# A change to a kernel

A Trainium2 kernel in Tile. Each change is traced through the code before it is run; then its result is given, and at the end why.

## The inputs

From the reference program:

~~~python
D_MODEL = 1024
BATCH = 1
SEQ = 1024
DEPTH = 1
DEC_BATCH = 8
DEC_SEQ = 16
PAST_LEN = 1024
CHUNK = 64
Q_BLOCK = 128
HG_HEADS = 4
HG_DK = 128
HG_DV = 128
MLA_HEADS = 4
MLA_NOPE = 128
MLA_ROPE = 64
MLA_V = 128
Q_LORA = 384
KV_LORA = 256
ROPE_THETA = 10000.0
MLA_SCALE = (MLA_NOPE + MLA_ROPE) ** -0.5
MIX_WIDTH = HG_HEADS * HG_DV + MLA_HEADS * MLA_V
IN_WIDTH = 2 * HG_HEADS * HG_DK + 2 * HG_HEADS * HG_DV + Q_LORA + KV_LORA + MLA_ROPE
D_FF = 2816
CONV_W = 3
EPS = 1e-6
kernel_name = 'hymba_hgrn2_mla_convglu_adaln_stream_step'
_drawn_inputs = setup_inputs
def setup_inputs(seed: int = 0) -> dict:
    key = jax.random.key(seed)
    ks = jax.random.split(key, 26)
    D = D_MODEL
    L = DEPTH
    def nrm(k, shape, scale):
        return jax.random.normal(k, shape, jnp.float32) * scale
    return {
        'x_prompt': nrm(ks[0], (BATCH, SEQ, D), 1.0),
        'x_sample': nrm(ks[1], (DEC_BATCH, DEC_SEQ, D), 1.0),
        'c_prompt': nrm(ks[2], (BATCH, D), 1.0),
        'c_sample': nrm(ks[3], (DEC_BATCH, D), 1.0),
        'cache_kv_latent': nrm(ks[4], (L, DEC_BATCH, PAST_LEN, KV_LORA), 1.0),
        'cache_k_rope': nrm(ks[5], (L, DEC_BATCH, PAST_LEN, MLA_ROPE), 1.0),
        'state_hgrn': nrm(ks[6], (L, DEC_BATCH, HG_HEADS, HG_DK, HG_DV), 0.5),
        'state_ffn_conv': nrm(ks[7], (L, DEC_BATCH, CONV_W - 1, D_FF), 1.0),
        'w_ada': nrm(ks[8], (L, D, 6 * D), 0.5 * D ** -0.5),
        'b_ada': nrm(ks[9], (L, 6 * D), 0.01),
        'norm_mix_gain': 1.0 + nrm(ks[10], (L, D), 0.02),
        'w_in': nrm(ks[11], (L, D, IN_WIDTH), D ** -0.5),
        'hg_lb_logits': nrm(ks[12], (L + 1, HG_HEADS * HG_DK), 0.1),
        'hg_norm_gain': 1.0 + nrm(ks[13], (L, HG_DV), 0.02),
        'mla_q_norm_gain': 1.0 + nrm(ks[14], (L, Q_LORA), 0.02),
        'mla_kv_norm_gain': 1.0 + nrm(ks[15], (L, KV_LORA), 0.02),
        'w_uq': nrm(ks[16], (L, Q_LORA, MLA_HEADS * (MLA_NOPE + MLA_ROPE)), Q_LORA ** -0.5),
        'w_uk': nrm(ks[17], (L, KV_LORA, MLA_HEADS, MLA_NOPE), KV_LORA ** -0.5),
        'w_uv': nrm(ks[18], (L, KV_LORA, MLA_HEADS, MLA_V), KV_LORA ** -0.5),
        'w_out': nrm(ks[19], (L, MIX_WIDTH, D), MIX_WIDTH ** -0.5),
        'norm_ffn_gain': 1.0 + nrm(ks[20], (L, D), 0.02),
        'w_up': nrm(ks[21], (L, D, 2 * D_FF), D ** -0.5),
        'conv_w': nrm(ks[22], (L, CONV_W, D_FF), CONV_W ** -0.5),
        'conv_b': nrm(ks[23], (L, D_FF), 0.01),
        'w_down': nrm(ks[24], (L, D_FF, D), D_FF ** -0.5),
        'final_norm_gain': 1.0 + nrm(ks[25], (D,), 0.02),
    }
def setup_inputs(seed=0):
    import zlib
    import numpy as np
    out = dict(_drawn_inputs(seed))
    spreads = {}
    factors = {'cache_kv_latent': 5.074,
     'cache_k_rope': 8.0,
     'norm_mix_gain': 2.996,
     'hg_norm_gain': 8.0,
     'mla_q_norm_gain': 8.0,
     'mla_kv_norm_gain': 3.011,
     'w_uq': 2.827,
     'w_uk': 3.138,
     'norm_ffn_gain': 8.876,
     'conv_b': 37.322,
     'final_norm_gain': 7.757}
    for name, (base, spread) in spreads.items():
        noise = np.random.default_rng([zlib.crc32(name.encode()), seed]).standard_normal(out[name].shape)
        drawn = base * np.exp(spread * noise) if base else spread * noise
        out[name] = __import__('jax').numpy.asarray(drawn.astype(out[name].dtype))
    for name, factor in factors.items():
        out[name] = (out[name] * factor).astype(out[name].dtype)
    return out
~~~

## The kernel

This version passes the check below. Parts that the changes do not touch are left out, as marked.

~~~python
import math
from contextlib import ExitStack
from itertools import chain
import numpy as np
import concourse.bacc as bacc
import concourse.bass as bass
import concourse.tile as tile
from concourse import mybir
from concourse.bass_utils import run_bass_kernel_spmd
F32 = mybir.dt.float32
F32R = mybir.dt.float32r
U8 = mybir.dt.uint8
# ... lines 13 to 15 left out
P = 128
DM = 1024
SEQ = 1024
NB = 8
DS = 16
NSMP = NB * DS
T = SEQ + NSMP
PAST = 1024
HH = 4
QL = 384
KVL = 256
ROPE = 64
DFF = 2816
NFF = DFF // P
EPS = 1e-6
SCALE = (128 + 64) ** -0.5
HSCALE = 128 ** -0.5
KT = DM // P
# ... lines 34 to 39 stand in the diff
SH1, SC1, G1, SH2, SC2, G2 = range(6)
ADA_BLOCKS = (
    [((SC1, i), (SH1, i)) for i in range(8)]
    + [((G1, 2 * i), (G1, 2 * i + 1)) for i in range(4)]
    + [((SC2, i), (SH2, i)) for i in range(8)]
    + [((G2, 2 * i), (G2, 2 * i + 1)) for i in range(4)]
)
V_BADA = 0
V_GMIX = 48
V_GFFN = 56
V_GFIN = 64
V_QG = 72
V_KVG = 75
V_HGG = 77
V_LB = 78
# ... lines 55 to 60 stand in the diff
    s = np.arange(P) % 32
    t = np.arange(32)
    for i, h in enumerate(LEVELS):
        if h == 0:
            ok = s[:, None] == t[None, :]
        else:
            ok = (
                (s[:, None] // (2 * h) == t[None, :] // (2 * h))
                & ((s[:, None] // h) % 2 == 0)
                & ((t[None, :] // h) % 2 == 1)
            )
        m[:, i] = ok
    return m
def _rope_tables():
    half = ROPE // 2
    inv = (10000.0 ** (-np.arange(half) / half)).astype(np.float32)
    pos = np.concatenate([np.arange(SEQ), np.tile(PAST + np.arange(DS), NB)]).astype(np.float32)
    ang = (pos[None, :] * inv[:, None]).astype(np.float32)
    cos = np.cos(ang.astype(np.float64)).astype(np.float32)
    sin = np.sin(ang.astype(np.float64)).astype(np.float32)
    return np.tile(cos, (4, 1)), np.concatenate([-sin, sin, -sin, sin], 0)
def layout(i):
# ... lines 83 to 85 left out
    x = np.concatenate([g["x_prompt"].reshape(SEQ, DM), g["x_sample"].reshape(NSMP, DM)], 0)
    r = {"x": c(x.T.reshape(KT, P, T))}
    cc = np.zeros((32, DM), f)
    cc[0] = g["c_prompt"][0]
    cc[1:9] = g["c_sample"]
    r["c"] = c(cc.T.reshape(KT, P, 32).transpose(1, 0, 2))
    wa = g["w_ada"][0].reshape(KT, P, 6, KT, P)
    r["w_ada"] = c(np.stack([
        np.concatenate([wa[:, :, m, j].transpose(1, 0, 2) for m, j in b], -1) for b in ADA_BLOCKS
    ]))
    w = g["w_in"][0]
    def unit(a):
        return a.reshape(a.shape[0] // P, P, a.shape[1]).transpose(1, 0, 2)
    def cols(a, o, n=P):
        return unit(a[:, o:o + n])
    kp = w[:, 2688:2752]
    r["w_in"] = c(np.stack(
        [cols(w, o + P * h) for h in range(HH) for o in (512, 1536, 0)]
        + [cols(w, 2048 + P * j) for j in range(5)]
        + [unit(np.concatenate([kp, kp], 1))]
    ))
    r["w_hi"] = c(np.stack([cols(w, 1024 + 256 * p, 256) for p in range(2)]))
# ... lines 108 to 116 left out
    r["lat"] = c(lat.reshape(NB, 8, P, KVL).transpose(0, 2, 1, 3))
    r["latT"] = c(lat.reshape(NB, PAST, 2, P).transpose(0, 3, 2, 1))
    r["kpeT"] = c(g["cache_k_rope"][0].transpose(0, 2, 1).reshape(NB // 2, P, PAST))
    r["st_h"] = c(g["state_hgrn"][0].transpose(1, 2, 0, 3))
    r["st_c"] = c(g["state_ffn_conv"][0].reshape(NB, 2, NFF, P).transpose(3, 2, 0, 1))
    wo = g["w_out"][0]
    r["w_out"] = c(np.stack([cols(wo, P * d) for d in range(KT)]))
    wu = g["w_up"][0]
    r["w_up"] = c(np.stack([np.stack([cols(wu, P * j), cols(wu, DFF + P * j)]) for j in range(NFF)]))
    r["w_down"] = c(g["w_down"][0].reshape(NFF, P, DM))
    def ch(a):
        return a.reshape(-1, P).T
# ... lines 129 to 137 left out
    blk = np.arange(P)[:, None] // DS
    bm = np.concatenate([blk % 4 == np.arange(4), blk % 2 == np.arange(2)], 1).astype(f)
    r["cst"] = c(np.concatenate([np.eye(P, dtype=f), np.ones((P, P), f), sel, bm], 1))
# ... lines 141 to 144 left out
OUTS = {
    "y": (KT, P, T),
    "lat_o": (2, P, T),
    "kpe_o": (ROPE, T),
    "sp_o": (HH, P, P),
    "ss_o": (HH, P, NB, P),
    "cv_o": (P, NFF, 9, 2),
}
def unlayout(o):
    y = o["y"].reshape(DM, T).T
    lat = o["lat_o"].reshape(KVL, T).T
    kpe = o["kpe_o"].T
    cv = o["cv_o"].transpose(2, 3, 1, 0).reshape(9, 2, DFF)
    c = np.ascontiguousarray
    return (
        c(y[:SEQ]).reshape(1, SEQ, DM),
        c(y[SEQ:]).reshape(NB, DS, DM),
        c(lat[:SEQ]).reshape(1, 1, SEQ, KVL),
        c(kpe[:SEQ]).reshape(1, 1, SEQ, ROPE),
        c(o["sp_o"]).reshape(1, 1, HH, P, P),
        c(cv[:1]).reshape(1, 1, 2, DFF),
        c(lat[SEQ:]).reshape(1, NB, DS, KVL),
        c(kpe[SEQ:]).reshape(1, NB, DS, ROPE),
        c(o["ss_o"].transpose(2, 0, 1, 3)).reshape(1, NB, HH, P, P),
        c(cv[1:]).reshape(1, NB, 2, DFF),
    )
class Layer:
    def __init__(self, tc, I, O, ctx):
# ... lines 173 to 183 stand in the diff
        return f"{s}{self.n}"
    def u(self, shape=(P, T), dt=F32, s="u"):
        return self.up.tile(list(shape), dt, tag="u", bufs=24, name=self.name(s))
    def b(self, shape=(P, T), dt=F32, s="b"):
        return self.up.tile(list(shape), dt, tag="b", bufs=12, name=self.name(s))
    def s(self, shape, dt=F32):
        return self.up.tile(list(shape), dt, tag="s", bufs=6, name=self.name("s"))
    def t(self, n=1, k="t"):
# ... lines 192 to 197 stand in the diff
        for _ in range(n):
            self.advance(self.bg)
        for _ in range(2):
            self.advance(self.slow)
    def advance(self, gens):
        for g in list(gens):
            if next(g, self) is self:
                gens.remove(g)
    def drain(self, gens=None):
        while gens or (gens is None and self.bg):
            self.advance(gens or self.bg)
    def wload(self, src, shape, eng=None, new=None):
        nc = self.nc
        w = new or self.w
        raw, hi, lo = w(shape), w(shape, F32R), w(shape, F32R)
        nc.sync.dma_start(raw, src)
        if eng == "both":
            with self.tc.high_priority():
                nc.scalar.copy(hi, raw)
                nc.vector.tensor_sub(lo[:, :7], raw[:, :7], hi[:, :7].bitcast(F32))
                nc.gpsimd.tensor_sub(lo[:, 7:], raw[:, 7:], hi[:, 7:].bitcast(F32))
            return hi, lo
# ... lines 220 to 227 stand in the diff
    def mm3(self, out, w, x, start, stop):
        mm = self.nc.tensor.matmul
        mm(out, lhsT=w[0], rhs=x[0], start=start, stop=False)
        mm(out, lhsT=w[0], rhs=x[1], start=False, stop=False)
        mm(out, lhsT=w[1], rhs=x[0], start=False, stop=stop)
    def rstd(self, r, v, l):
        nc = self.nc
        nc.scalar.activation(l, v, AF.Ln)
        nc.scalar.activation(r, l, AF.Exp, scale=-0.5)
        nc.vector.tensor_mul(l, r, r)
        nc.vector.scalar_tensor_tensor(l, v, -0.5, l, op0=ALU.mult, op1=ALU.mult)
        nc.vector.scalar_tensor_tensor(r, l, 1.5, r, op0=ALU.add, op1=ALU.mult)
    def ms(self, v, sq, n, tag="bg"):
        nc = self.nc
        w = sq.shape[-1]
        for o in range(0, w, 512):
            m = min(512, w - o)
            p = self.ps(tag)
            nc.tensor.matmul(p[:, :m], lhsT=self.ones, rhs=sq[:, o:o + m], start=True, stop=True)
            nc.vector.tensor_scalar(v[:, o:o + m], p[:, :m], 1.0 / n, EPS, op0=ALU.mult, op1=ALU.add)
    def explog(self):
        self.tc.keep_in_program_order(self.nc.scalar.preload_act_table_set("natural_log_exp_and_others"))
    def constants(self):
        nc, I = self.nc, self.I
        self.vec = self.const([P, NV])
        cst = self.const([P, 2 * P + 24])
        self.ident, self.ones = cst[:, :P], cst[:, P:2 * P]
        self.sel, self.of4, self.of2 = cst[:, 2 * P:2 * P + 18], cst[:, 2 * P + 18:2 * P + 22], cst[:, 2 * P + 22:]
        self.msk = self.const([P, len(LEVELS), 32], U8)
        self.mod = self.const([P, 6, KT, 9])
        self.sc = [self.const([P, KT, 32]) for _ in range(2)]
        self.explog()
# ... lines 260 to 262 left out
        nc.vector.tensor_copy(self.ones_r, one.to_broadcast([P, P]))
        self.ct = self.s([P, KT, 32])
        nc.sync.dma_start(self.ct, I["c"])
        self.xs = [self.b(s="x") for _ in range(KT)]
        for kt in range(KT):
            nc.sync.dma_start(self.xs[kt][:, :TG], I["x"][kt, :, :TG])
            if kt == 2:
                nc.sync.dma_start(cst, I["cst"])
        nc.sync.dma_start(self.vec, I["vecs"])
    def prepare(self):
        nc, I = self.nc, self.I
# ... lines 274 to 276 left out
        nc.scalar.activation(sg, self.ct[:, :, :9], AF.Exp, scale=-1.0)
# ... lines 278 to 281 left out
        V = self.vec
        nc.vector.tensor_scalar_add(V[:, V_BADA + 8 * SC1:V_BADA + 8 * SC1 + 8], V[:, V_BADA + 8 * SC1:V_BADA + 8 * SC1 + 8], 1.0)
        nc.vector.tensor_scalar_add(V[:, V_BADA + 8 * SC2:V_BADA + 8 * SC2 + 8], V[:, V_BADA + 8 * SC2:V_BADA + 8 * SC2 + 8], 1.0)
        nc.vector.tensor_scalar_mul(V[:, V_QG:V_QG + 3], V[:, V_QG:V_QG + 3], SCALE)
        a, b = V[:, V_LB:V_LB + 4], V[:, V_LB + 4:V_LB + 8]
# ... lines 287 to 301 left out
    def ada_load(self, b, new=None):
# ... lines 303 to 313 left out
    def ada_out(self, part, bs):
# ... lines 315 to 319 left out
        res = self.ps("bg")
        for j in range(2):
            nc.tensor.matmul(res[:, 9 * n * j:9 * n * (j + 1)], lhsT=sb[:, P * j:P * j + P], rhs=self.sel[:, :9 * n], start=True, stop=True)
        for q, b in enumerate(bs):
            for j, (m, i) in enumerate(ADA_BLOCKS[b]):
                bias = self.vec[:, V_BADA + 8 * m + i:V_BADA + 8 * m + i + 1]
# ... lines 326 to 334 left out
        part = self.ps("bg")
# ... lines 336 to 343 left out
                part = part or self.ps("bg")
                self.ada_mm(part, self.sc[i], w, i == 0, i == 1)
            yield from self.ada_out(part, (b, b + 1))
    def smod(self, m, i):
        return self.mod[:, m, i, 1:9].unsqueeze(2).to_broadcast([P, NB, DS])
    def modulate(self, t, kt, sc, sh, lo, hi):
        nc = self.nc
        n = min(hi, SEQ) - lo
        if n > 0:
            nc.scalar.activation(t[:, :n], t[:, :n], AF.Identity, bias=self.mod[:, sh, kt, 0:1], scale=self.mod[:, sc, kt, 0:1])
        if hi > SEQ:
            v = t[:, n:].rearrange("p (b t) -> p b t", t=DS)
            nc.vector.tensor_mul(v, v, self.smod(sc, kt))
            nc.vector.tensor_add(v, v, self.smod(sh, kt))
    def front(self):
        nc, I = self.nc, self.I
        cs = [slice(TG * g, TG * g + TG) for g in range(NTG)]
        xs = self.xs
        h = self.h = [(self.u(dt=F32R, s="hh"), self.u(dt=F32R, s="hl")) for _ in range(KT)]
        r = {}
        def load(g):
            for kt in range(KT):
                nc.sync.dma_start(xs[kt][:, cs[g]], I["x"][kt, :, cs[g]])
        def weight(src, shape, new):
            raw, hi, lo = [f(shape, t) for f, t in zip(new, (F32, F32R, F32R))]
# ... lines 369 to 375 left out
        def stats(g):
            c = cs[g]
            p = self.ps("bg")
            l = self.s([P, TG])
            for kt in range(KT):
                if g == 0:
                    sq = l if kt == KT - 1 else self.s([P, TG])
# ... lines 383 to 397 left out
        def prep(kt, g):
# ... lines 399 to 410 left out
        W, wa = [], []
# ... lines 412 to 439 left out
            banks += [self.ps("mm") for _ in range(4)] + [self.ps("bg") for _ in range(2)]
# ... lines 441 to 475 left out
        outs = [self.u(s="po") for _ in range(3)]
        vs = [self.u([P, NT, P], s="v") for _ in range(2)]
# ... lines 478 to 490 left out
            b = [self.ps("mm") for _ in range(3)]
# ... lines 492 to 504 left out
                p = self.ps("mm")
# ... lines 506 to 509 left out
    def fill(self):
        while self.queue and len(self.ahead) < 2:
            self.ahead.append(self.wload(*self.queue.pop(0)))
    def next_weight(self):
        self.fill()
        w = self.ahead.pop(0)
        self.fill()
        return w
    def unit(self, j, scale=None, steps=4, new=None):
# ... lines 519 to 533 left out
    def vpair(self, pr, steps=3):
        nc = self.nc
        ws = [self.next_weight() for _ in range(2)]
        vs = [self.u([P, NT, P], s="v") for _ in range(2)]
# ... lines 538 to 549 left out
    def hgrn(self, hd, hf, hg, hq, v):
        nc, I = self.nc, self.I
        s0 = self.b([P, NB, P], s="s0")
        nc.sync.dma_start(s0, I["st_h"][hd])
        f, gate = self.b(s="f"), self.b(s="gate")
# ... lines 555 to 569 left out
        for li, h in enumerate(LEVELS + (32,)):
# ... lines 571 to 573 left out
            else:
                X = self.b(s="X")
# ... lines 576 to 593 left out
            pb = self.ps("bg")
# ... lines 595 to 608 left out
            pv = pb[:, :32 * nt].rearrange("p (j t) -> p j t", t=32)
# ... lines 610 to 616 left out
        X = self.b([P, 8, 2, 64], s="X")
# ... lines 618 to 630 left out
        pb = self.ps("bg")
# ... lines 632 to 642 left out
            pb = self.ps("bg")
# ... lines 644 to 649 left out
            pb = self.ps("bg")
# ... lines 651 to 664 left out
        pu = [self.ps("bg") for _ in range(2)]
# ... lines 666 to 672 left out
        pb = self.ps("bg")
# ... lines 674 to 680 left out
        ot, sq = self.b(s="ot"), self.b(s="sq")
# ... lines 682 to 684 left out
            pb = self.ps("bg")
# ... lines 686 to 701 left out
            p = self.ps("bg")[:, :TG]
# ... lines 703 to 710 left out
    def phase_b(self):
        self.mix = [self.dp.tile([P, T], F32, name=self.name("mix")) for _ in range(8)]
        vs = [None] * HH
        units = [(self.I["w_in"][j], [P, KT, P]) for j in range(18)]
        pair = [(self.I["w_hi"][1, :, 4 * i:4 * i + 4], [P, 4, 256]) for i in range(2)]
        self.queue = units[3:9] + pair + units[9:18]
        self.ahead = []
        for hd in range(HH):
            if hd == 0:
                (hf, hg, hq), vs[:2] = self.front()
            else:
                hf, hg, hq = self.unit(3 * hd), self.unit(3 * hd + 1), self.unit(3 * hd + 2, HSCALE)
            if hd == 2:
                vs[2:] = self.vpair(1)
            self.drain()
# ... lines 726 to 728 left out
    def normed(self, tiles, g, n):
        nc, V = self.nc, self.vec
        acc, sq = self.b(s="acc"), self.b(s="sq")
# ... lines 732 to 801 left out
    def mla_in(self):
        nc, I, V = self.nc, self.I, self.vec
        cq = [self.unit(12 + j, steps=3) for j in range(3)]
        lat = []
        self.drain()
# ... lines 807 to 809 left out
        self.cos, self.sin = self.b(s="cos"), self.b(s="sin")
# ... lines 811 to 813 left out
        lat.append(self.unit(15, steps=2, new=self.b))
        lat.append(self.unit(16, steps=2, new=self.b))
        self.drain()
        self.bg.append(self.latent_kv(lat))
        kp = self.unit(17, steps=2)
        self.drain()
# ... lines 820 to 823 left out
        order = (4, 0, 1, 2, 3, 5)
        wq = {}
        for n, u in enumerate(order):
            if n % 2 == 0:
                pr = order[n:n + 2]
                raw, hi, lo = self.w([P, 2, 3, P]), self.w([P, 2, 3, P], F32R), self.w([P, 2, 3, P], F32R)
# ... lines 830 to 835 left out
            if n == 3:
                self.wuk, self.wuv = [], []
                for a, m in ((self.wuk, "w_uk"), (self.wuv, "w_uv")):
                    raw, hi, lo = self.w([P, 2, 512]), self.u([P, 2, 512], F32R), self.u([P, 2, 512], F32R)
# ... lines 840 to 847 left out
            else:
                new = self.u if u == 4 else self.b
                raw = new(s="qr")
# ... lines 851 to 867 left out
    def keys(self, pr):
        nc = self.nc
        K = []
# ... lines 871 to 882 left out
        V = []
# ... lines 884 to 898 left out
        for p, _ in pieces:
# ... lines 900 to 916 left out
    def scores(self, h, pj, K):
        nc, mm = self.nc, self.nc.tensor.matmul
# ... lines 919 to 921 left out
        for i in (2 * pj, 2 * pj + 1):
# ... lines 923 to 927 left out
            pieces = []
# ... lines 929 to 942 left out
    def weights_t(self, pj, Ps):
# ... lines 944 to 946 left out
        for k in range(0, nk, 2):
            pb = self.ps("bg")
            last = k == nk - 2
# ... lines 950 to 962 left out
        po = self.ps("bg")
# ... lines 964 to 975 left out
    def sample_mla(self):
        nc, I, mm = self.nc, self.I, self.nc.tensor.matmul
# ... lines 978 to 981 left out
            p = self.ps("bg")
# ... lines 983 to 987 left out
        p = self.ps("bg")
# ... lines 989 to 991 left out
        for pr in range(NB // 2):
            bs = (2 * pr, 2 * pr + 1)
# ... lines 994 to 1021 left out
            new = self.s([P, DS])
            pb = self.ps("bg")
# ... lines 1024 to 1027 left out
                ps.append(self.ps("bg"))
# ... lines 1029 to 1037 left out
            for o in range(2):
                nc.scalar.activation(pt[:, 512 * o:512 * o + 512], ps[o], AF.Exp, bias=mx[0], accum_out=ls[o])
            for j, b in enumerate(bs):
                r = slice(64 * j, 64 * j + 64)
                nc.scalar.activation(pt[r, PAST + DS * b:PAST + DS * b + DS], new[r], AF.Exp, bias=mx[0][r], accum_out=ls[2][r])
# ... lines 1043 to 1050 left out
            for o in range(0, NT, 4):
                m = min(4, NT - o)
                pb = self.ps("bg")
                for j in range(m):
                    with self.tc.high_priority():
                        nc.tensor.transpose(pb[:, P * j:P * j + P], pt[:, P * (o + j):P * (o + j) + P], self.ident)
                nc.scalar.copy(PT[:, o:o + m], pb[:, :P * m].rearrange("p (j t) -> p j t", t=P))
            yield
            po = self.ps("bg")
            for k in range(NT):
                for j in range(2):
                    rhs = ln if k == 8 else ln_[j][k // 4][:, k % 4]
                    mm(po[64 * j:64 * j + 64, :KVL], lhsT=PT[:, k, 64 * j:64 * j + 64], rhs=rhs, start=k == 0, stop=k == NT - 1, tile_position=(0, 64 * j))
# ... lines 1064 to 1066 left out
            pb = self.ps("bg")
            for c in range(2):
                nc.tensor.transpose(pb[:, P * c:P * c + P], ol[:, P * c:P * c + P], self.ident)
            for j, b in enumerate(bs):
                for c in range(2):
                    nc.scalar.copy(ql[:, c, b], pb[:, P * c + 64 * j:P * c + 64 * j + 64].rearrange("p (h t) -> p h t", t=DS))
            yield
        wv = self.u([P, 2, 512], s="wv")
        nc.sync.dma_start(wv, I["w_uv"])
        pb = self.ps("bg")
        for h in range(HH):
            for c in range(2):
                mm(pb[:, P * h:P * h + P], lhsT=wv[:, c, P * h:P * h + P], rhs=ql[:, c, :, h], start=c == 0, stop=c == 1)
        os_ = self.u([P, HH, P], s="os")
        nc.scalar.copy(os_, pb.rearrange("p (h t) -> p h t", t=P))
        for h in range(HH):
            nc.scalar.dma_start(self.mix[4 + h][:, SEQ:], os_[:, h])
        yield
    def phase_c(self):
        nc = self.nc
        self.mla_in()
        soft, turned = None, None
        for pr in range(2):
            K, V = self.keys(pr)
            if pr == 1:
                self.bg.append(self.sample_mla())
            for i in range(2):
                h = 2 * pr + i
                for pj in range(4):
                    Ps = self.scores(h, pj, K[i])
                    if turned:
                        self.values(*turned)
                    turned = soft and (soft[0], soft[1], self.weights_t(soft[1], soft[2]), soft[3])
# ... lines 1100 to 1133 stand in the diff
        if first:
            nc.scalar.activation(acc, x, AF.Square)
        else:
# ... lines 1137 to 1300 stand in the diff
        for i, a in enumerate(parts):
            nc.tensor.matmul(p, lhsT=self.ones, rhs=a, start=i == 0, stop=i == len(parts) - 1)
        nc.vector.tensor_scalar(v, p, 1.0 / DM, EPS, op0=ALU.mult, op1=ALU.add)
        yield
# ... lines 1305 to 1315 stand in the diff
def body(tc, I, O):
    with ExitStack() as ctx:
        L = Layer(tc, I, O, ctx)
        L.constants()
        L.phase_b()
        L.phase_c()
        L.phase_d()
        L.ffn()
def kernel(**inputs):
    arrays = layout(inputs)
    nc = bacc.Bacc("TRN2", target_bir_lowering=False, num_devices=1)
    I = {k: nc.dram_tensor(f"in_{k}", a.shape, mybir.dt.from_np(a.dtype), kind="ExternalInput").ap() for k, a in arrays.items()}
    O = {k: nc.dram_tensor(f"out_{k}", list(s), F32, kind="ExternalOutput").ap() for k, s in OUTS.items()}
    with tile.TileContext(nc) as tc:
        body(tc, I, O)
    r = run_bass_kernel_spmd(nc, [{f"in_{k}": a for k, a in arrays.items()}], core_ids=[0])
    return unlayout({k: r.results[0][f"out_{k}"] for k in OUTS})
~~~

## The check

Each version is built for the chip and then run in the instruction-level simulator with its race detector on. The run must end, and the outputs must be finite and agree with the reference within bounds. A version can fail by a data race, a semaphore race, a deadlock, NaN or inf, wrong values, a read of memory that it has not written, or a refusal by the build. The simulator fills memory that was never written with NaN and refuses most reads of bytes that still belong to an earlier tile. Tile gives a tile its slot at its first write; tiles of one tag take their slots in the order in which the code first writes them, while other ready work may be reordered; a deadlock over slots is found when the kernel is built. The race detector takes semaphore waits and drains, with what follows from them, as order. Queue order serves between TensorE's matmuls and transposes, except in the row-tile case below; on another engine it does not order a compute instruction's write after an earlier compute instruction's read, whatever the distance. It also counts as data races, when nothing orders them, two engines on one PSUM bank and 32-partition quadrant, reads included; two matmuls from different row tiles of one tiling mode into one bank and quadrant; and two Pool instructions in which different Q7 cores both read or both write the same 16 partitions, the cores being counted from each operand's start partition. A wait on an engine's compute instruction covers its earlier compute instructions. Most reads of SBUF or PSUM bytes last written under another tensor's name are refused, padding included.

## Change 1, to the kernel above

~~~diff
--- before.py
+++ after.py
@@ -34,6 +34,7 @@
 TG = 384
 NTG = 3
 NT = T // P
+HALF = T // 4
 EXT = 2 + SEQ + NB * (DS + 2)
 CV = EXT - 2
 NEG = -3.0e38
@@ -55,6 +56,7 @@
 V_CW = 86
 V_CB = 152
 NV = 174
+FB11, FB22, FB21, FT1, FT2, FT3, FT4 = range(7)
 LEVELS = (0, 1, 2, 4, 8, 16)
 def _masks():
     m = np.zeros((P, len(LEVELS), 32), np.float32)
@@ -173,11 +175,12 @@
         self.tc, self.nc, self.I, self.O = tc, tc.nc, I, O
         e = ctx.enter_context
         self.cp = e(tc.tile_pool(name="cp", bufs=1))
+        self.pp = e(tc.tile_pool(name="pp", bufs=1, space=bass.MemoryType.PSUM))
+        self.dp = e(tc.tile_pool(name="dp", bufs=1, space=bass.MemoryType.DRAM))
         self.wp = e(tc.tile_pool(name="wp", bufs=1))
         self.up = e(tc.tile_pool(name="up", bufs=1))
-        self.pp = e(tc.tile_pool(name="pp", bufs=1, space=bass.MemoryType.PSUM))
-        self.dp = e(tc.tile_pool(name="dp", bufs=1, space=bass.MemoryType.DRAM))
         self.n = 0
+        self.slabs = {}
         self.bg, self.slow = [], []
     def name(self, s):
         self.n += 1
@@ -192,6 +195,24 @@
         return self.up.tile([P, n], F32, tag="t", bufs=12, name=self.name(k))
     def ps(self, tag="mm"):
         return self.pp.tile([P, 512], F32, tag=tag, bufs=4, name=self.name(tag))
+    def w(self, shape, dt=F32):
+        return self.wp.tile(list(shape), dt, tag="w", bufs=7, name=self.name("w"))
+    def slab(self, kind, i, dt):
+        if (kind, i, dt) not in self.slabs:
+            self.slabs.pop((kind, i, F32 if dt == F32R else F32R), None)
+            n = self.name(kind)
+            if kind == "W":
+                t = self.wp.tile([P, DM], dt, tag="w", bufs=7, name=n)
+            else:
+                t = self.up.tile([P, T if kind == "U" else EXT], dt, tag=kind.lower(), bufs=24 if kind == "U" else 12, name=n)
+            self.slabs[kind, i, dt] = t
+        return self.slabs[kind, i, dt]
+    def U(self, i, n=T):
+        return self.slab("U", i, F32R)[:, :n]
+    def B(self, i, n=T, dt=F32):
+        return self.slab("B", i, dt)[:, :n]
+    def W(self, i, dt=F32R, n=DM):
+        return self.slab("W", i, dt)[:, :n]
     def const(self, shape, dt=F32):
         return self.cp.tile(list(shape), dt, name=self.name("c"))
     def step(self, n):
@@ -220,8 +241,6 @@
         nc.scalar.copy(hi, raw)
         (eng or nc.gpsimd).tensor_sub(lo, raw, hi.bitcast(F32))
         return hi, lo
-    def w(self, shape, dt=F32):
-        return self.wp.tile(list(shape), dt, tag="w", bufs=7, name=self.name("w"))
     def split(self, hi, lo, raw):
         self.nc.scalar.copy(hi, raw)
         self.nc.vector.tensor_sub(lo, raw, hi.bitcast(F32))
@@ -1100,34 +1119,9 @@
                     soft = (h, pj, Ps, V)
                     self.step(2)
         self.values(*turned)
-        self.queue = [(self.I["w_out"][d], [P, KT, P], "both") for d in range(KT)] * NTG
-        self.queue += [(self.I["w_up"][j, i], [P, KT, P], nc.vector) for j, i in ((0, 0), (1, 0), (0, 1))]
-        self.fill()
+        self.queue, self.ahead, self.n_out = list(range(KT)) * 2, [], 0
+        self.out_weights()
         self.values(soft[0], soft[1], self.weights_t(soft[1], soft[2]), soft[3])
-    def mixed(self, g, ms, new=None):
-        nc = self.nc
-        for k in range(0, KT, 3):
-            n = min(3, KT - k)
-            raw, hi, lo = (new or self.u)([P, 3, TG], s="mr"), self.u([P, 3, TG], F32R, s="mh"), self.u([P, 3, TG], F32R, s="ml")
-            for i in range(n):
-                nc.sync.dma_start(raw[:, i], self.mix[k + i][:, TG * g:TG * g + TG])
-            self.split(hi[:, :n], lo[:, :n], raw[:, :n])
-            ms += [(hi[:, i], lo[:, i]) for i in range(n)]
-            yield
-    def proj_out(self, g, ms, steps=2):
-        nc = self.nc
-        c = slice(TG * g, TG * g + TG)
-        acc = self.s([P, TG])
-        for d in range(KT):
-            nc.sync.dma_start(self.x2[d][:, c], self.I["x"][d, :, c])
-            w = self.next_weight()
-            p = self.ps()
-            for k in range(KT):
-                self.mm3(p[:, :TG], (w[0][:, k], w[1][:, k]), ms[k], k == 0, k == KT - 1)
-            self.residual(self.x2[d], p, d, c, G1)
-            self.sumsq(acc, self.x2[d][:, c], d == 0, nc.vector)
-            self.step(steps)
-        return acc
     def sumsq(self, acc, x, first, eng=None):
         nc = self.nc
         eng = eng or nc.gpsimd
@@ -1137,164 +1131,321 @@
             sq = self.s([P, TG])
             nc.scalar.activation(sq, x, AF.Square)
             eng.tensor_add(acc, acc, sq)
-    def norm2(self, g, acc):
-        nc = self.nc
-        c = slice(TG * g, TG * g + TG)
-        r, v = self.s([P, TG]), self.s([P, TG])
-        self.ms(v, acc, DM)
+    def out_weights(self):
+        nc = self.nc
+        while self.queue and len(self.ahead) < 2:
+            i = self.n_out % 2
+            self.n_out += 1
+            raw, hi, lo = [a.rearrange("p (k n) -> p k n", n=P) for a in (self.W(5 + i, F32), self.W(2 * i), self.W(2 * i + 1))]
+            nc.sync.dma_start(raw, self.I["w_out"][self.queue.pop(0)])
+            with self.tc.high_priority():
+                nc.scalar.copy(hi, raw)
+                nc.vector.tensor_sub(lo[:, :7], raw[:, :7], hi[:, :7].bitcast(F32))
+                nc.gpsimd.tensor_sub(lo[:, 7:], raw[:, 7:], hi[:, 7:].bitcast(F32))
+            self.ahead.append((hi, lo))
+    def mixed(self, hf, ms):
+        nc = self.nc
+        n = 2 * HALF
+        for k in range(0, KT, 2):
+            raw, hi, lo = self.u([P, 2, n], s="mr"), self.u([P, 2, n], F32R, s="mh"), self.u([P, 2, n], F32R, s="ml")
+            for i in range(2):
+                nc.sync.dma_start(raw[:, i], self.mix[k + i][:, n * hf:n * hf + n])
+            self.split(hi, lo, raw)
+            ms += [(hi[:, i], lo[:, i]) for i in range(2)]
+            yield
+    def x2_slab(self, hf, k):
+        return self.B(4 + k).rearrange("p (two n) -> p two n", two=2)
+    def proj_out(self, hf, ms, steps):
+        nc = self.nc
+        n = 2 * HALF
+        base = n * hf
+        st = self.B(10).rearrange("p (two n) -> p two n", two=2) if hf == 0 else self.u([P, 2, n], s="st")
+        acc, sq = st[:, 0], st[:, 1]
+        for d in range(KT):
+            x2 = self.x2_slab(hf, d % 4)[:, d // 4]
+            nc.sync.dma_start(x2, self.I["x"][d, :, base:base + n])
+            self.out_weights()
+            w = self.ahead.pop(0)
+            self.out_weights()
+            for c in (slice(0, HALF), slice(HALF, n)):
+                p = self.ps()
+                for k in range(KT):
+                    self.mm3(p[:, :HALF], (w[0][:, k], w[1][:, k]), [a[:, c] for a in ms[k]], k == 0, k == KT - 1)
+                self.residual(x2[:, c], p, d, base + c.start, G1)
+                self.step(steps)
+            nc.scalar.dma_start(self.x2d[d][:, base:base + n], x2)
+            nc.scalar.activation(sq if d else acc, x2, AF.Square)
+            if d:
+                nc.vector.tensor_add(acc, acc, sq)
+        return acc
+    def form_slabs(self, hf):
+        if hf == 0:
+            s = [self.U(i) for i in range(14)]
+        else:
+            s = [self.U(i) for i in range(14, 20)] + [self.B(i, T, F32R) for i in range(4, 8)] + [self.U(i) for i in range(20, 24)]
+        s = [a.rearrange("p (k n) -> p k n", n=HALF) for a in s]
+        order = (FB11, FB21, FB22, FT1, FT2, FT4, FT3)
+        return {f: (s[2 * i], s[2 * i + 1]) for i, f in enumerate(order)}
+    def norm2(self, hf, acc, forms):
+        nc = self.nc
+        n = 2 * HALF
+        base = n * hf
+        rv = self.B(11).rearrange("p (two n) -> p two n", two=2) if hf == 0 else self.u([P, 2, n], s="rv")
+        r, v = rv[:, 0], rv[:, 1]
+        for i in range(2):
+            c = slice(HALF * i, HALF * i + HALF)
+            p = self.ps("bg")[:, :HALF]
+            nc.tensor.matmul(p, lhsT=self.ones, rhs=acc[:, c], start=True, stop=True)
+            nc.vector.tensor_scalar(v[:, c], p, 1.0 / DM, EPS, op0=ALU.mult, op1=ALU.add)
         yield
         self.rstd(r, v, acc)
         yield
-        for d in range(KT):
+        forms.update(self.form_slabs(hf))
+        if hf == 0:
+            bs = [self.B(i).rearrange("p (k n) -> p k n", n=HALF) for i in range(4)]
+        else:
+            bs = [self.B(2).rearrange("p (k n) -> p k n", n=HALF)] + [self.u([P, 4, HALF], s="nb") for _ in range(3)]
+        b12, b11, b22, b21 = bs
+        for k in range(4):
+            x = self.x2_slab(hf, k)
+            nc.vector.tensor_mul(x, x, r.unsqueeze(1).to_broadcast([P, 2, n]))
+            for i, outs in enumerate(((b12, b11), (b22, b21))):
+                d = k + 4 * i
+                for c, o in enumerate(outs):
+                    lo = base + HALF * c
+                    m = max(0, min(HALF, SEQ - lo))
+                    nc.scalar.activation(o[:, k, :m], x[:, i, HALF * c:HALF * c + m], AF.Identity, bias=self.mod[:, SH2, d, 0:1], scale=self.mod[:, SC2, d, 0:1])
+                    if m < HALF:
+                        y, z = [a.rearrange("p (b t) -> p b t", t=DS) for a in (x[:, i, HALF * c + m:HALF * c + HALF], o[:, k, m:])]
+                        nc.vector.tensor_mul(z, y, self.smod(SC2, d))
+                        nc.vector.tensor_add(z, z, self.smod(SH2, d))
             yield
-            t = self.s([P, TG])
-            with self.tc.high_priority():
-                nc.gpsimd.tensor_mul(t, self.x2[d][:, c], r)
-            self.modulate(t, d, SC2, SH2, TG * g, TG * g + TG)
-            self.split(self.h2[d][0][:, c], self.h2[d][1][:, c], t)
+        def split(f, x):
+            self.split(*forms[f], x)
+        split(FB11, b11)
+        yield
+        split(FB21, b21)
+        yield
+        nc.vector.tensor_sub(b11, b12, b11)
+        split(FB22, b22)
+        yield
+        nc.vector.tensor_sub(b12, b22, b12)
+        nc.vector.tensor_sub(b22, b22, b11)
+        split(FT1, b11)
+        yield
+        split(FT2, b22)
+        nc.vector.tensor_sub(b21, b21, b22)
+        yield
+        split(FT4, b21)
+        yield
+        split(FT3, b12)
+        yield
+    def residual(self, x2, p, d, lo, m):
+        nc = self.nc
+        n = x2.shape[-1]
+        k = min(n, SEQ - lo)
+        nc.vector.scalar_tensor_tensor(x2[:, :k], p[:, :k], self.mod[:, m, d, 0:1], x2[:, :k], op0=ALU.mult, op1=ALU.add)
+        if k < n:
+            t = self.tmp()
+            nc.vector.tensor_mul(t.rearrange("p (b t) -> p b t", t=DS), p[:, k:n].rearrange("p (b t) -> p b t", t=DS), self.smod(m, d))
+            nc.vector.tensor_add(x2[:, k:], x2[:, k:], t)
     def phase_d(self):
-        self.x2 = [self.b(s="x2") for _ in range(KT)]
-        self.h2 = [(self.u(dt=F32R, s="h2h"), self.u(dt=F32R, s="h2l")) for _ in range(KT)]
-        ms0, ms1, ms2 = [], [], []
+        self.x2d = [self.dp.tile([P, T], F32, name=self.name("x2d")) for _ in range(KT)]
+        self.forms = {}, {}
+        ms0, ms1 = [], []
         self.drain([self.mixed(0, ms0)])
-        acc0 = self.proj_out(0, ms0)
-        self.drain([self.mixed(1, ms1)])
-        def second():
-            n = self.norm2(0, acc0)
+        self.bg = [chain(*self.bg, self.mixed(1, ms1))]
+        acc0 = self.proj_out(0, ms0, 2)
+        self.drain()
+        self.drain(self.slow) if self.slow else None
+        self.bg.append(self.norm2(0, acc0, self.forms[0]))
+        acc1 = self.proj_out(1, ms1, 1)
+        self.drain()
+        self.prep = self.prepare_up(0)
+        self.pieces = [next(self.prep) for _ in range(7)]
+        self.drain([self.norm2(1, acc1, self.forms[1])])
+    def prepare_up(self, j):
+        nc, I = self.nc, self.I
+        a, v = [self.B(i, DM).rearrange("p (k n) -> p k n", n=P) for i in (10, 11)]
+        nc.sync.dma_start(a, I["w_up"][j, 0])
+        nc.sync.dma_start(v, I["w_up"][j, 1])
+        yield
+        def form(i, x):
+            t = self.W(i).rearrange("p (two k n) -> p two k n", two=2, n=P)
+            self.split(t[:, 0], t[:, 1], x)
+            return t[:, 0], t[:, 1]
+        hi, lo = [self.W(i).rearrange("p (k n) -> p k n", n=P) for i in (0, 1)]
+        self.split(hi, lo, a)
+        yield [(hi[:, :4], lo[:, :4]), (hi[:, 4:], lo[:, 4:])]
+        s1 = self.slab("B", 9, F32)[:, T // 2:T // 2 + 512].rearrange("p (k n) -> p k n", n=P)
+        nc.vector.tensor_add(s1, v[:, :4], v[:, 4:])
+        nc.vector.tensor_sub(v[:, :4], a[:, :4], v[:, :4])
+        nc.vector.tensor_sub(a[:, :4], s1, a[:, :4])
+        yield form(2, a[:, :4])
+        yield form(3, s1)
+        yield form(4, v[:, :4])
+        yield form(5, v[:, 4:])
+        nc.vector.tensor_sub(a[:, 4:], a[:, 4:], a[:, :4])
+        yield form(6, a[:, 4:])
+    def tmp(self):
+        return self.s([P, P])
+    def ffn(self):
+        nc = self.nc
+        self.gd = [self.dp.tile([P, T], F32, name=self.name("gd")) for _ in range(NFF)]
+        sin, sout = [self.s([P, NFF, NB, 2]) for _ in range(2)]
+        tail = self.s([P, NFF, 2])
+        nc.sync.dma_start(sin, self.I["st_c"])
+        for j in range(NFF):
+            self.up_pair(j, sin, sout, tail)
+        nc.scalar.dma_start(self.O["cv_o"][:, :, :NB], sout)
+        nc.scalar.dma_start(self.O["cv_o"][:, :, NB], tail)
+        self.down()
+    def up_pair(self, j, sin, sout, tail):
+        nc, V = self.nc, self.vec
+        e = self.slab("B", (1, 3)[j % 2], F32)
+        c, v = self.slab("B", 2, F32), self.B(0)
+        nc.gpsimd.memset(e[:, :2], 0.0)
+        nc.gpsimd.tensor_copy(self.seqs(e, 2)[:, :, :2], sin[:, j])
+        (_, (a11, a12), s2, s1, s3, a22, s4) = self.pieces
+        nxt = self.prepare_up(j + 1) if j + 1 < NFF else iter(())
+        self.pieces = [next(nxt, None)]
+        X, Y, W = {}, {}, {}
+        p1, u3 = [self.slab("B", i, F32)[:, :T // 2].rearrange("p (h n) -> p h n", h=2) for i in (8, 9)]
+        u2 = self.slab("B", 8, F32)[:, T // 2:T].rearrange("p (h n) -> p h n", h=2)
+        def mult(acc, w, f, h, start, stop):
+            hi, lo = self.forms[h][f]
+            out = acc[h][:, :HALF]
+            for k in range(4):
+                for i, (l, x) in enumerate(((w[0], hi), (w[0], lo), (w[1], hi))):
+                    nc.tensor.matmul(out, lhsT=l[:, k], rhs=x[:, k], start=start and k == 0 and i == 0, stop=stop and k == 3 and i == 2, skip_group_check=True)
+        def snap(t, h):
+            nc.scalar.copy(t[:, h], X[h][:, :HALF])
+        def put_a(s, acc, h, i):
+            lo = 2 * HALF * h + HALF * i
+            hi = min(lo + HALF, SEQ)
+            nc.vector.tensor_add(e[:, 2 + lo:2 + hi], s[:, h, :hi - lo], acc[h][:, :hi - lo])
+            if hi - lo < HALF:
+                x, y = [q.rearrange("p (b t) -> p b t", t=DS) for q in (s[:, h, hi - lo:], acc[h][:, hi - lo:HALF])]
+                nc.vector.tensor_add(self.seqs(e, 2)[:, :, 2:], x, y)
+        def do_p1(h):
+            X[h] = self.ps("mm")
+            mult(X, a11, FB11, h, True, True)
+            snap(p1, h)
+        def do_p2(h):
+            Y[h] = self.ps("bg")
+            mult(Y, a12, FB21, h, True, True)
+            put_a(p1, Y, h, 1)
+        def do_p6(h):
+            mult(X, s2, FT2, h, False, True)
+            snap(u2, h)
+        def do_p5(h):
+            W[h] = self.ps("bg")
+            mult(W, s1, FT1, h, True, True)
+        def do_p7(h):
+            mult(X, s3, FT3, h, False, True)
+            snap(u3, h)
+            o = 2 * HALF * h
+            nc.vector.tensor_add(v[:, o:o + HALF], u3[:, h], W[h][:, :HALF])
+        def do_p4(h):
+            mult(X, a22, FT4, h, False, True)
+            o = 2 * HALF * h + HALF
+            nc.scalar.copy(v[:, o:o + HALF], X[h][:, :HALF])
+        def do_p3(h):
+            mult(W, s4, FB22, h, False, True)
+            put_a(u2, W, h, 0)
+        steps = (do_p1, do_p2, do_p6, do_p5, do_p7, do_p4, do_p3)
+        def more():
+            self.pieces.append(next(nxt, None))
+        if j in (0, NFF - 1):
+            for h in range(2):
+                for f in steps:
+                    f(h)
             for _ in range(5):
-                yield next(n)
-            yield from self.mixed(2, ms2, self.b)
-            yield from n
-        self.bg = [chain(*self.bg, second())]
-        acc1 = self.proj_out(1, ms1, 2)
+                more()
+        else:
+            for i, f in enumerate(steps):
+                for h in range(2):
+                    f(h)
+                if i >= 2:
+                    more()
+        nc.gpsimd.tensor_copy(sout[:, j], e[:, SEQ:SEQ + 18 * 8].rearrange("p (n c) -> p n c", c=18)[:, :, :2])
+        nc.gpsimd.tensor_copy(tail[:, j], e[:, EXT - 2:])
+        w = [V[:, V_CW + NFF * i + j:V_CW + NFF * i + j + 1] for i in range(3)]
+        nc.scalar.activation(c[:, :CV], e[:, :CV], AF.Identity, bias=V[:, V_CB + j:V_CB + j + 1], scale=w[0])
+        for i in (1, 2):
+            nc.vector.scalar_tensor_tensor(c[:, :CV], e[:, i:i + CV], w[i], c[:, :CV], op0=ALU.mult, op1=ALU.add)
+        nc.scalar.activation(c[:, :CV], c[:, :CV], AF.Gelu)
+        nc.vector.tensor_mul(v[:, :SEQ], v[:, :SEQ], c[:, :SEQ])
+        vs = v[:, SEQ:].rearrange("p (b t) -> p b t", t=DS)
+        nc.vector.tensor_mul(vs, vs, self.seqs(c, 2)[:, :, :DS])
+        nc.scalar.dma_start(self.gd[j], v)
+        more()
+    def down(self):
+        nc, I, V = self.nc, self.I, self.vec
+        LAST = 2
+        count = 0
+        def two(a):
+            return a[:, :896].rearrange("p (two n) -> p two n", two=2)
+        wraw = [self.B(10, DM), self.B(11, DM)] + [self.W(i, F32) for i in range(4)]
+        graw = [self.B(1, 896)] + [self.W(i, F32, 896) for i in (4, 5)]
+        def load(jp, c):
+            nonlocal count
+            n = c.stop - c.start
+            s = [self.U(6 * (count % 4) + i) for i in range(6)]
+            out = []
+            for i in range(2):
+                raw = wraw[(2 * count + i) % 6]
+                nc.sync.dma_start(raw, I["w_down"][2 * jp + i])
+                wh, wl = [a[:, :DM] for a in s[2 * i:2 * i + 2]]
+                self.split(wh, wl, raw)
+                out.append((wh, wl))
+            gr = two(graw[count % 3])
+            for i in range(2):
+                nc.sync.dma_start(gr[:, i, :n], self.gd[2 * jp + i][:, c])
+            gh, gl = [two(a) for a in s[4:]]
+            self.split(gh[:, :, :n], gl[:, :, :n], gr[:, :, :n])
+            count += 1
+            return [(2 * jp + i, out[i], (gh[:, i, :n], gl[:, i, :n])) for i in range(2)]
+        for ci, c in enumerate((slice(704, T), slice(256, 704), slice(0, 256))):
+            n = c.stop - c.start
+            last = c.start == 0
+            x2 = [two(self.B(((4, 5, 6, 7), (0, 3, 2, 8))[ci % 2][d // 2], 896))[:, d % 2, :n] for d in range(KT)]
+            pd = [self.ps("mm" if d < 4 else "bg") for d in range(KT)]
+            def mult(d, j, w, g):
+                self.mm3(pd[d][:, :n], [a[:, P * d:P * d + P] for a in w], g, j == 0, j == NFF - 1)
+            for jp in range(NFF // 2 - LAST):
+                for j, w, g in load(jp, c):
+                    for d in range(KT):
+                        mult(d, j, w, g)
+                self.step(1)
+            for d in range(KT):
+                nc.sync.dma_start(x2[d], self.x2d[d][:, c])
+            wg = [a for jp in range(NFF // 2 - LAST, NFF // 2) for a in load(jp, c)]
+            acc, sq = [two(self.B(9, 896))[:, i, :n] for i in range(2)]
+            for d in range(KT):
+                for j, w, g in wg:
+                    mult(d, j, w, g)
+                x = x2[d]
+                self.residual(x, pd[d], d, c.start, G2)
+                nc.scalar.activation(sq if d else acc, x, AF.Square)
+                if 0 < d < KT - last:
+                    nc.vector.tensor_add(acc, acc, sq)
+                if d in self.pool_d(c):
+                    nc.scalar.mul(x, x, V[:, V_GFIN + d:V_GFIN + d + 1])
+            if c.stop == T:
+                self.explog()
+            vr = [two(self.W(6, F32, 896))[:, i, :n] for i in range(2)]
+            self.bg.append(self.final(c, x2, [acc, sq] if last else [acc], *vr))
         self.drain()
-        self.bg.append(self.norm2(1, acc1))
-        acc2 = self.proj_out(2, ms2)
-        self.drain()
-        self.bg.append(self.norm2(2, acc2))
-    def residual(self, x2, p, d, c, m):
-        nc = self.nc
-        lo, hi = c.start, min(c.stop, SEQ)
-        nc.vector.scalar_tensor_tensor(x2[:, lo:hi], p[:, :hi - lo], self.mod[:, m, d, 0:1], x2[:, lo:hi], op0=ALU.mult, op1=ALU.add)
-        if c.stop > SEQ:
-            t = self.s([P, P])
-            nc.vector.tensor_mul(t.rearrange("p (b t) -> p b t", t=DS), p[:, hi - lo:T - lo].rearrange("p (b t) -> p b t", t=DS), self.smod(m, d))
-            nc.vector.tensor_add(x2[:, SEQ:], x2[:, SEQ:], t)
-    def ffn(self):
-        nc, I, V = self.nc, self.I, self.vec
-        sin, sout = self.s([P, NFF, NB, 2]), self.s([P, NFF, 9, 2])
-        nc.sync.dma_start(sin, I["st_c"])
-        groups = [(q, 2) for q in range(0, NFF - 4, 2)] + [(NFF - 4, 4)]
-        ext, cv, wa, wv, pv = {}, {}, {}, {}, {}
-        for q, GR in groups:
-            gs = []
-            def up_a(j, gg):
-                if j not in ext:
-                    ext[j] = self.b([P, EXT], s="ext")
-                    wa[j] = self.next_weight() if q == 0 and j < 2 else self.wload(I["w_up"][j, 0], [P, KT, P])
-                    nc.gpsimd.memset(ext[j][:, :2], 0.0)
-                    nc.gpsimd.tensor_copy(self.seqs(ext[j], 2)[:, :, :2], sin[:, j])
-                for g in gg:
-                    p = self.ps()
-                    self.gemm(p, wa[j], g)
-                    self.step(2)
-                    lo, hi = TG * g, min(TG * g + TG, SEQ)
-                    nc.scalar.copy(ext[j][:, 2 + lo:2 + hi], p[:, :hi - lo])
-                    if hi - lo < TG:
-                        nc.scalar.copy(self.seqs(ext[j], 2)[:, :, 2:], p[:, hi - lo:TG].rearrange("p (b t) -> p b t", t=DS))
-            def conv(j):
-                e = ext[j]
-                nc.gpsimd.tensor_copy(sout[:, j, :8], e[:, SEQ:SEQ + 18 * 8].rearrange("p (n c) -> p n c", c=18)[:, :, :2])
-                nc.gpsimd.tensor_copy(sout[:, j, 8], e[:, EXT - 2:])
-                c = cv[j] = self.b([P, EXT], s="cv")
-                w = [V[:, V_CW + NFF * i + j:V_CW + NFF * i + j + 1] for i in range(3)]
-                nc.vector.tensor_scalar(c[:, :CV], e[:, :CV], w[0], V[:, V_CB + j:V_CB + j + 1], op0=ALU.mult, op1=ALU.add)
-                for i in (1, 2):
-                    nc.vector.scalar_tensor_tensor(c[:, :CV], e[:, i:i + CV], w[i], c[:, :CV], op0=ALU.mult, op1=ALU.add)
-                nc.scalar.activation(c[:, :CV], c[:, :CV], AF.Gelu)
-            def up_v(j, gg):
-                if j not in wv:
-                    wv[j] = self.next_weight() if j == 0 else self.wload(I["w_up"][j, 1], [P, KT, P])
-                for g in gg:
-                    pv[j, g] = self.ps()
-                    self.gemm(pv[j, g], wv[j], g)
-            def gate(j):
-                t = self.b(s="g")
-                c = cv[j]
-                for g in range(NTG):
-                    p = pv[j, g]
-                    lo, hi = TG * g, min(TG * g + TG, SEQ)
-                    nc.vector.tensor_mul(t[:, lo:hi], c[:, lo:hi], p[:, :hi - lo])
-                    if hi - lo < TG:
-                        nc.vector.tensor_mul(
-                            t[:, SEQ:].rearrange("p (b t) -> p b t", t=DS),
-                            self.seqs(c, 2)[:, :, :DS], p[:, hi - lo:TG].rearrange("p (b t) -> p b t", t=DS))
-                gh, gl = self.u(dt=F32R, s="gh"), self.u(dt=F32R, s="gl")
-                self.split(gh, gl, t)
-                gs.append((gh, gl))
-            js = range(q, q + GR)
-            if q == 0:
-                for j in js:
-                    up_a(j, (0, 1))
-                up_v(0, (0, 1))
-                self.drain()
-                for j in js:
-                    up_a(j, (2,))
-                    conv(j)
-                up_v(0, (2,))
-                gate(0)
-                up_v(1, (0, 1, 2))
-                gate(1)
-            else:
-                for j in js:
-                    if j > q:
-                        up_a(j, (0, 1, 2))
-                    conv(j)
-                    up_v(j, (0, 1, 2))
-                    gate(j)
-            end = q + GR == NFF
-            if not end:
-                up_a(q + GR, (0, 1, 2))
-            ws = [self.wload(I["w_down"][j], [P, DM], nc.vector if end else None, self.u if j > q + 1 else None) for j in js]
-            cols = [slice(704, T), slice(256, 704), slice(0, 256)] if end else [slice(TG * g, TG * g + TG) for g in range(NTG)]
-            order = [(d, c) for c in cols for d in range(KT)] if end else [(d, c) for d in range(KT) for c in cols]
-            for d, c in order:
-                n = c.stop - c.start
-                p = self.ps("bg")
-                for i in range(GR):
-                    self.mm3(p[:, :n], [a[:, P * d:P * d + P] for a in ws[i]], [a[:, c] for a in gs[i]], i == 0, i == GR - 1)
-                self.residual(self.x2[d], p, d, c, G2)
-                if end:
-                    last = c.start == 0
-                    x = self.x2[d][:, c]
-                    if d == 0:
-                        acc, sq = self.u([P, n]), self.u([P, n])
-                    nc.scalar.activation(sq if d else acc, x, AF.Square)
-                    if 0 < d < KT - last:
-                        nc.vector.tensor_add(acc, acc, sq)
-                    if d in self.pool_d(c):
-                        nc.scalar.mul(x, x, V[:, V_GFIN + d:V_GFIN + d + 1])
-                    if d == KT - 1:
-                        if c.stop == T:
-                            self.explog()
-                        self.bg.append(self.final(c, [acc, sq] if last else [acc]))
-                    else:
-                        self.step(1)
-        self.drain()
-        nc.scalar.dma_start(self.O["cv_o"], sout)
     def seqs(self, a, o):
         return a[:, SEQ + o:SEQ + o + NB * (DS + 2)].rearrange("p (b t) -> p b t", t=DS + 2)
-    def gemm(self, p, w, g):
-        c = slice(TG * g, TG * g + TG)
-        for k in range(KT):
-            self.mm3(p[:, :TG], (w[0][:, k], w[1][:, k]), [a[:, c] for a in self.h2[k]], k == 0, k == KT - 1)
     def pool_d(self, c):
         return (1, 2, 4) if c.start == 0 else () if c.stop == T else (1, 2, 3, 5, 6, 7)
-    def final(self, c, parts):
+    def final(self, c, x2, parts, v, r):
         nc = self.nc
         last = c.start == 0
         n = c.stop - c.start
-        v, r, l = self.u([P, n]), self.u([P, n]), parts[0]
+        l = parts[0]
         if not last:
             yield
         p = self.ps()[:, :n]
@@ -1305,11 +1456,11 @@
         self.rstd(r, v, l)
         yield
         for d in range(KT):
-            y = self.u([P, n], s="y")
+            y = x2[d]
             if d in self.pool_d(c):
-                nc.gpsimd.tensor_mul(y, self.x2[d][:, c], r)
+                nc.gpsimd.tensor_mul(y, x2[d], r)
             else:
-                nc.vector.scalar_tensor_tensor(y, self.x2[d][:, c], self.vec[:, V_GFIN + d:V_GFIN + d + 1], r, op0=ALU.mult, op1=ALU.mult)
+                nc.vector.scalar_tensor_tensor(y, x2[d], self.vec[:, V_GFIN + d:V_GFIN + d + 1], r, op0=ALU.mult, op1=ALU.mult)
             (nc.scalar if last and d % 2 else nc.sync).dma_start(self.O["y"][d, :, c], y)
             if d % 2:
                 yield
~~~

### Trace

1. The diff, hunk by hunk.
 - Constants: `HALF = T // 4` = 288; form indices `FB11..FT4` = 0..6.
 - `__init__`: the pool order changes and a dict `self.slabs` is added.
 - `slab/U/B/W`: cached tiles in tags "u" (24), "b" (12) and "w" (7), keyed by (kind, index, dtype).
 - `w` moves, unchanged.
 - End of `phase_c`: the queue becomes 16 indices and `out_weights` loads into W slabs.
 - Old `mixed`, `proj_out` and `norm2` go. The new ones work on halves of 576 columns, with x2 in `x2_slab`, statistics in B10/B11 or "u" tiles, and forms in U slabs and B4..7.
 - `residual`, `phase_d`, `prepare_up`, `ffn`, `up_pair` and `down` are rewritten: x2 and gates go through DRAM, PSUM tags are "mm" and "bg".
 - `gemm` goes; `final` takes x2, v and r as arguments and writes y in place.

2. The slab cache. When a key is absent, `self.slabs.pop((kind, i, F32 if dt == F32R else F32R), None)` drops the tile of the other dtype, and a new tile with a new name is made. A call with the other dtype therefore never views the old bytes: it gives a fresh, unwritten tile. Each change of dtype needs a write before its first read.

3. W slabs. `out_weights` uses W5, W6 as F32 and W0..W3 as F32R: six of seven slots. `queue` has 16 entries and `proj_out` pops one per d, 8 per half. `prepare_up(0)` writes W0..W3 again, then W4 (seventh slot), then W5 and W6 as F32R. The F32 W5 and W6 were last read by the out-projection splits, so their slots come free. Each new W tile of `prepare_up` is written by `self.split` before a matmul reads it. In `down`, `W(i, F32)` is first written by DMA. No slot cycle is seen here.

4. `prepare_up` yields None, the pair, then five forms: seven items, as `range(7)` takes and `up_pair` unpacks. In a middle trip, `more()` runs after steps 2 to 6, five times, plus the first `next` and the last `more()`: seven. The first refill writes W0 and W1 after p1 and p2 have used `a11` and `a12`; the next writes W2 after `do_p5`, while `s2` was last used in `do_p6`. The order holds in program order, and Tile makes the waits.

5. PSUM in `up_pair`. X[0] and X[1] take two "mm" banks; Y and W take four "bg" banks. `start=True` is used once for each of X, Y and W, each in its own bank, and later products have `start=False`. The Trainium skill's PSUM page says that a `first_mm` matmul clears bits, that `last_mm` has no effect, and that a synchronised read in the middle of a group is allowed. So `snap` between products is sound on the chip.

6. "u" slots. `mixed(0)` and `mixed(1)` keep eight each. `proj_out(0)` ends before `norm2(0)` writes U0..U13, so U0..13 + ms1 (8) + `st` = 23. In `norm2(1)`: 14 + U14..19 + three "nb" = 23, with `rv` gone after the k loop. At FT4, `b11` and `b22` have been read for the last time, so U20 and U21 fit. At FT3, U22 and U23 make 24 with `b21` released. This closes. What the remaining `sample_mla` and slow generators hold stands partly in lines left out.

7. `x2_slab`. It is `return self.B(4 + k).rearrange(...)`; the argument `hf` is not used. Do the two halves then collide? `phase_d` does `self.bg.append(self.norm2(0, ...))` and then `proj_out(1, ms1, 1)`, with no drain between. Each d calls `self.step(1)` twice.
 - d=0: DMA into B4[:,0]. Step 1 runs norm2 to its first yield, step 2 runs `rstd`.
 - d=1: DMA into B5[:,0]. Step 3 runs norm2's k=0, which reads B4[:,0].
 B4[:,0] now holds half 1's d=0. Step 4 runs k=1 and multiplies B5 in place, before `nc.scalar.dma_start(self.x2d[d]...)` for d=1. At d=2 the DMA comes before step 5 (k=2), which reads B6. At d=3 the DMA comes after step 6 (k=3), so k=3 escapes.
 Tile orders these accesses as the program writes them, so this is no race. Half 0's normalized rows for d=0, 1, 2 come from half 1's data, and x2d[1] receives scaled data. Finite wrong values follow, certain on every schedule.

8. The same function in `norm2(1)`. First, `forms.update(self.form_slabs(hf))` with hf=1 evaluates `[self.B(i, T, F32R) for i in range(4, 8)]`. The keys ("B", 4..7, F32R) are absent, so the F32 tiles that `proj_out(1)` filled are popped and four F32R tiles are made. Next, for k=0, `x = self.x2_slab(hf, k)` calls `self.B(4)` with F32. That key has just been popped; the F32R one is popped in its turn and a third tile is made.
 Who writes it before the first read? The next line is `nc.vector.tensor_mul(x, x, r.unsqueeze(1)...)`, which reads x. No DMA, copy or memset to that new tile stands between. The same holds for k=1, 2 and 3. The x2 data remains in the old tiles, which no name in the dict reaches any more.

9. Does the build stop earlier on "b" slots? Tiles written before this: B0..3, B4..7 (old F32), B10, B11, and B9 by `s1` when the first pieces are prepared: 11 of 12. The old B4..7 have their last access in `proj_out(1)` (or in `norm2(0)`, drained before), so one free and four released slots serve the four new F32 tiles, whose first write is the tensor_mul itself. They are last read in the k loop. The F32R B4..7 kept in `forms` are first written by `split(FT1, ...)` and `split(FT2, ...)`, after that. B8 comes in `up_pair`, for 0..3, 8..11 and F32R 4..7 = 12. No cycle forms.

10. What do the bytes of the new tiles hold? Either bytes last written under another tile's name (old B4..7 or earlier "b" tiles) or, less likely, bytes never written. Under the check, the first is refused as a read and the second is unwritten memory. All of `x` is read, 1152 columns, so no part escapes.

11. `down`, briefly. For its first column block `self.B(4..7, 896)` makes new F32 tiles after the F32R forms are done, and `nc.sync.dma_start(x2[d], self.x2d[d][:, c])` writes them before `residual` reads them. The gate tiles `gr` are loaded by DMA from `gd` before `split`. The dtype change is covered by writes here, unlike in step 8.

12. Pool operands in the new code (`lo[:, 7:]`, memset of `e`, the copies into `e`, `sout` and `tail`, `tensor_mul(y, x2[d], r)`) are all SBUF. The PSUM reads go to VectorE and ScalarE, so GpSimd's lack of PSUM access is respected.

13. Weighing. Two certain faults share one line. The overwrite of half 0 in step 7 comes earlier in the program, but shows only when finished outputs are compared. The unwritten tile in `norm2(1)`, step 8, stops the run at the read, before any comparison. No slot deadlock was found to come earlier at the build. The forecast is a refused read in `norm2(1, ...)`, at `nc.vector.tensor_mul(x, x, ...)` on the fresh F32 tile of B4.

Verdict before the run: it reads memory that it has not written, or goes out of bounds (chance of passing: 3 in 100).

### Result

The version deadlocked.

~~~text
DeadlockException: Deadlock detected!
Tile W1344_13028 (needed by I-13100, InstDMACopy from kernel.py::1398) is waiting for a slot of tag 'w' of pool 'wp' (bufs=7); all of that tag's slots are held by W1159_8124, W1160_8127, W1161_8131, W987_6697, W988_6698, W990_6704, W991_6705.
Tile B1172_8153 (needed by I-8213, InstTensorTensor from kernel.py::246) is waiting for a slot of tag 'b' of pool 'up' (bufs=12); all of that tag's slots are held by B1022_6805, B1114_7580, B1134_7668, B1135_7669, B1136_7670, B1137_7671, B1158_8116, B1171_8152, B1182_8163, B1183_8173, B1184_8183, B1185_8193.
Tile bg1220_8498 (needed by I-8499, InstMatmult from kernel.py::1320) is waiting for a slot of tag 'bg' of pool 'pp' (bufs=4); all of that tag's slots are held by bg1213_8266, bg1214_8293, bg1216_8360, bg1217_8388.
Tile U1176_8157 (needed by I-8218, InstTensorTensor from kernel.py::246) is waiting for a slot of tag 'u' of pool 'up' (bufs=24); all of that tag's slots are held by U1120_7654, U1121_7655, U1122_7656, U1123_7657, U1124_7658, U1125_7659, U1126_7660, U1127_7661, U1128_7662, U1129_7663, U1130_7664, U1131_7665, U1132_7666, U1133_7667, U1165_8146, U1166_8147, U1167_8148, U1168_8149, U1169_8150, U1170_8151, U1175_8156, nb1179_8160, nb1180_8161, nb1181_8162.
If the tiles on a line above must be live at the same time, raise bufs= for their tag or give some of them another tag.
  line 1480, in kernel: with tile.TileContext(nc) as tc:
~~~

## Trying a fix

On its 'b' line, B1172 (`lo` of FT1) waits. The names, in creation order, make the holders B10, B11, B0..3, B9, F32R B4 (B1171), and B1182 to B1185: 12. Step 8 found how those last four arise: `form_slabs(1)` drops the F32 keys 4..7, then `x2_slab` makes fresh tiles. Step 9 released them after the k loop, but their keys stay cached, and `down` gets them again from `self.B(..., 896)`. They are held until `down`, which waits for `up_pair`, which needs FT1: a cycle. The 'w', 'bg' and 'u' lines follow from it. `norm2` must take its x2 views before `form_slabs`; that also cures step 8's unwritten read. Step 7's overwrite needs the k loop of `norm2(0)` to precede `proj_out(1)`; six `next` calls complete it, and the splits still overlap.

~~~diff
--- before.py
+++ after.py
@@ -1201,4 +1201,5 @@
         self.rstd(r, v, acc)
         yield
+        xs = [self.x2_slab(hf, k) for k in range(4)]
         forms.update(self.form_slabs(hf))
         if hf == 0:
@@ -1208,5 +1209,5 @@
         b12, b11, b22, b21 = bs
         for k in range(4):
-            x = self.x2_slab(hf, k)
+            x = xs[k]
             nc.vector.tensor_mul(x, x, r.unsqueeze(1).to_broadcast([P, 2, n]))
             for i, outs in enumerate(((b12, b11), (b22, b21))):
@@ -1259,5 +1260,8 @@
         self.drain()
         self.drain(self.slow) if self.slow else None
-        self.bg.append(self.norm2(0, acc0, self.forms[0]))
+        n0 = self.norm2(0, acc0, self.forms[0])
+        for _ in range(6):
+            next(n0)
+        self.bg.append(n0)
         acc1 = self.proj_out(1, ms1, 1)
         self.drain()
~~~

The old F32 B4..7 now end in the k loop of `norm2(1)`, so seven other slabs, four F32R tiles and later B8 make exactly 12, and `down` makes new F32 tiles that a DMA writes first. Half 0 is consumed before half 1 overwrites it. The 'u' count also reaches 24 exactly. The remaining risk is a fault that the deadlock hid, in `up_pair` or `down`, or a race on code never yet simulated; a pass is more likely than not. Chance of passing: 74 in 100.

The patched version gave wrong values.

~~~text
output 0 (1, 1024, 1024): relative error 1.366e+00 (under 2e-2 is asked for); farthest at (0, 284, 1017): -67.90985870361328 for 61.94947814941406
output 1 (8, 16, 1024): relative error 1.297e+00 (under 2e-2 is asked for); farthest at (2, 9, 143): 77.7968521118164 for -27.990406036376953
output 2 (1, 1, 1024, 256): relative error 5.582e-07 (under 2e-2 is asked for); farthest at (0, 0, 274, 85): 9.430075645446777 for 9.430086135864258
output 3 (1, 1, 1024, 64): relative error 5.577e-07 (under 2e-2 is asked for); farthest at (0, 0, 503, 37): 3.6522064208984375 for 3.6522152423858643
output 4 (1, 1, 4, 128, 128): relative error 2.097e-06 (under 2e-2 is asked for); farthest at (0, 0, 1, 29, 50): 4.047102451324463 for 4.047133445739746
output 5 (1, 1, 2, 2816): relative error 1.156e+00 (under 2e-2 is asked for); farthest at (0, 0, 0, 27): -17.980573654174805 for 21.074277877807617
[cut]
~~~

### A second try, on top of the first

The deadlock is gone; a fault that it hid shows. In what is printed before the cut, outputs 0, 1 and 5 are wrong while 2, 3 and 4 agree, so it lies after the latent and state outputs. `phase_c` loads out-projection weights 0 and 1 into W0/W1 and W2/W3. At d=0 `proj_out` pops weight 0, and the second `self.out_weights()` finds one entry in `ahead`, so `n_out % 2` = 0 writes weight 2 over W0/W1 before `mm3` reads them. Slabs are cached, so no new tile protects the old bytes; Tile keeps this wrong order. Product d uses weight d+2, and across the halves likewise. The refill must follow the products; the call before the next pop does that. The printed refills in `prepare_up` and `down` follow their uses.

~~~diff
--- before.py
+++ after.py
@@ -1167,5 +1167,4 @@
             self.out_weights()
             w = self.ahead.pop(0)
-            self.out_weights()
             for c in (slice(0, HALF), slice(HALF, n)):
                 p = self.ps()
~~~

At d+1 the remaining call refills the pair that product d has finished with, then pops the other pair; 16 entries still serve 16 products. No tile is added, so the slot counts stay. The recounted Strassen products, accumulations in PSUM and slab reuse in `down` give the right terms. The run ended without a race or refused read, so the remaining risk is a second wrong value; a pass is likely. Chance of passing: 88 in 100.

The patched version passed the check.

The second run confirms the patched version for the check; it was not run on a chip. The two patches together cure the deadlock and the overwritten weights. The first gives up placing the statistics and k loop of `norm2(0)` among the products of `proj_out(1)`. No run tested the six `next` calls alone. "Product d uses weight d+2" fails for the last two products: the queue is empty by then, so they use their own weights.

## Why change 1 failed

The deciding rule is that a slot stays held until its tile's last access, and a cached key prolongs that to the last access made through a later lookup; the message lists B1182 to B1185 among the holders. With the later F32R tiles the demand was 15, and 16 with B8. Before the change, `self.x2` kept the x2 tiles. `wload` made new tiles for each weight; for a cached slab, Tile keeps the program's order, right or wrong.

On a chip. The build stops while the instructions are being ordered, so no program exists and nothing reaches a chip.

The trace in hindsight. Step 11 failed: it says `self.B(4..7, 896)` in `down` "makes new F32 tiles". The dict's last entries were F32, put there by `x2_slab` in step 8, so the lookup returns them. Step 9 then assumed they are "last read in the k loop" and closed the count.

Step 8's unwritten read follows from the code, but the build stops first; the `xs` list removes it too. Step 7's overwrite also follows from the code, though no run showed it alone; in the patched version the six `next` calls finish the k loop before `proj_out(1, ...)`. Step 7 also missed that x2d[2] is damaged, because step 5 scales B6 between d=2's two column blocks.

Step 3 counted the W slots and missed the order: the `out_weights` after the pop refills the pair that the coming products still read. Wrong values remained in the first try's run, and the run passed once that call was removed.

To carry over. When tiles are cached by key and dtype, follow each key through every later lookup to learn which tile it returns, and count slots to that tile's last access, not to the end of the loop that made it. Check also that each refill of a cached tile comes after the last read of its old contents.
